# A change to a kernel

A Trainium2 kernel in raw Bass. Each change is traced through the code before it is run; then its result is given, and at the end why.

## The inputs

From the reference program:

~~~python
D_MODEL = 1024
BATCH = 1
SEQ = 512
DEPTH = 1
PLE_DIM = 256
NSA_HEADS = 8
NSA_KV_GROUPS = 2
NSA_REP = NSA_HEADS // NSA_KV_GROUPS
NSA_HEAD_DIM = 64
NSA_WIDTH = NSA_HEADS * NSA_HEAD_DIM
CMP_BLOCK = 32
CMP_STRIDE = 16
SEL_BLOCK = 64
N_SEL = 16
WINDOW = 512
SEL_Q_CHUNK = 16
MLA_HEADS = 8
Q_LORA = 256
KV_LORA = 128
QK_NOPE = 64
QK_ROPE = 32
V_DIM = 64
MLA_WIDTH = MLA_HEADS * V_DIM
ROPE_THETA = 10000.0
MAX_POS_OFFSET = 4096
D_FF = 2816
CONV_WIDTH = 3
Q_BLOCK = 128
EPS = 1e-6
NEG = -1e30
BIG = 1e9
IN_SIZES = (NSA_WIDTH, 6 * NSA_KV_GROUPS * NSA_HEAD_DIM, 3 * NSA_HEADS, Q_LORA, KV_LORA, QK_ROPE, 2 * D_MODEL)
N_IN = NSA_WIDTH + 6 * NSA_KV_GROUPS * NSA_HEAD_DIM + 3 * NSA_HEADS + Q_LORA + KV_LORA + QK_ROPE + 2 * D_MODEL
DEPTH_2 = 2
CHUNK = 64
N_A = DEPTH_2 // 2
N_B = DEPTH_2 - N_A
HGRN_EXPAND = 128
HGRN_HEADS = D_MODEL // 128
HGRN_FDIM = HGRN_HEADS * HGRN_EXPAND
HGRN_VDIM = D_MODEL // HGRN_HEADS
DIFF_HEADS = D_MODEL // 128
REL_BUCKETS = 32
def setup_inputs(seed=0):
    out = dict(first_inputs(seed))
    for name, value in second_inputs(seed + 1).items():
        if name != "x":
            out[name + "_2"] = value
    return out
def setup_inputs(seed=0):
    import zlib
    import numpy as np
    out = dict(_drawn_inputs(seed))
    spreads = {}
    factors = {'nsa_pos_k': 7.295,
     'nsa_ck_b1': 23.104,
     'nsa_cv_b1': 3.869,
     'mla_g_q': 3.298,
     'b_conv': 3.005,
     'b_norm_pre_2': 5.26,
     'b_norm_post_2': 2.934,
     'b_subln_2': 3.035}
    for name, (base, spread) in spreads.items():
        noise = np.random.default_rng([zlib.crc32(name.encode()), seed]).standard_normal(out[name].shape)
        drawn = base * np.exp(spread * noise) if base else spread * noise
        out[name] = jnp.asarray(drawn.astype(out[name].dtype))
    for name, factor in factors.items():
        out[name] = (out[name] * factor).astype(out[name].dtype)
    return out
~~~

## The kernel

This version passes the check below. Parts that the changes do not touch are left out, as marked.

~~~python
import math
from contextlib import ExitStack
import numpy as np
# ... lines 4 to 9 stand in the diff
ACT = mybir.ActivationFunctionType
AX_X = mybir.AxisListType.X
P = 128
T, D = 512, 1024
TT = T // P
KD = D // P
# ... lines 16 to 19 left out
CMP_L, CMP_S = 32, 16
# ... lines 21 to 24 left out
QK = NOPE + ROPE
O_KV = NH * DH
O_TOK = O_KV + 6 * G2 * DH
NTOK = 3 * NH + QL + KVL + ROPE
O_MERGE = O_TOK + NTOK
FF = 2816
NFF = FF // P
PLE = 256
THETA = 10000.0
HH = D // P
FF2 = 4 * D
NFF2 = FF2 // P
LEVELS = (1, 2, 4, 8, 16, 32, 64)
HW2 = T // 2
# ... lines 39 to 44 stand in the diff
TRI = 1280
def rel_segments():
    half = BUCKETS // 2
# ... lines 48 to 64 left out
    slots = []
# ... lines 66 to 101 left out
    for half in range(2):
# ... lines 103 to 131 left out
GROUPS = [("q", 4, "act"), ("kv01", 2, "act"), ("kv24", 2, "act"), ("kv35", 4, "vec"), ("tok", 8, "vec"),
# ... lines 133 to 135 left out
def group_table():
    at, by, out = 0, {"act": 0, "vec": 0, "conv": 0}, {}
    for name, n, reader in GROUPS:
        out[name] = (at, reader, by[reader])
        at += n
# ... lines 141 to 148 stand in the diff
    return u if u < U_DIFF else J_DIFF + (u - U_DIFF) // 2
def program(nc, t, out):
    with ExitStack() as ctx:
        ctx.enter_context(nc.allow_non_contiguous_dma(reason="a few hundred biases and positions, once"))
        def sb(name, shape, dt=F32):
            return ctx.enter_context(nc.sbuf_tensor(name, shape, dt))
        def sem(name):
# ... lines 156 to 166 stand in the diff
        small = sb("small", [P, 256])
        negh = sb("negh", [P, 8])
        lvmask = sb("lvmask", [P, len(LEVELS), HW2], U8)
        idmask = sb("idmask", [P, T], U8)
        def big(a, n):
            return BIG[:, a:a + n]
# ... lines 173 to 181 left out
        tok = big(14624, TT * NTOK).rearrange("p (t c) -> p t c", t=TT)
# ... lines 183 to 193 left out
        uT = BIG[:, :].rearrange("p (f t) -> p f t", t=T)
# ... lines 195 to 198 left out
        hQ, hF, hK = (big(4096 * i, 4096).rearrange("p (h t) -> p h t", h=HH) for i in range(3))
# ... lines 200 to 205 left out
        qp, ks = PB[:, 3584:4096], PB[:, 4096:4608]
        kst = PB[:, 4608:4608 + 384].rearrange("p (c k) -> p c k", c=3)
# ... lines 208 to 214 stand in the diff
        rbt = PB[0:2 * HH, 4480:4480 + BUCKETS]
        lamt = PB[:, 4608:4864].rearrange("p (a d) -> p a d", a=4)
        stage = PB[:, 0:5 * P].rearrange("p (a c) -> p a c", a=5)
# ... lines 218 to 224 stand in the diff
        pmin, psum_, prec = (small[:, a:a + 12].rearrange("p (b q) -> p b q", b=3) for a in (40, 52, 64))
# ... lines 226 to 238 left out
        C_GAIN = {"mix": 0, "ffn": 8, "hgrn": 16, "mlp0": 24, "kv": 32, "dq": 40, "mlp1": 48}
        C_GQ, C_GKV, C_BCONV = 56, 58, 59
        NROW = 2 * FF // P
        C_CONV = C_BCONV + NROW
        CUT = 3 * NROW // 2
# ... lines 244 to 248 left out
        x_in, small_in, lam_in, rows_in, pos_in, p_in, sub_in = (sem(s) for s in (
            "x_in", "small_in", "lam_in", "rows_in", "pos_in", "p_in", "sub_in"))
        ring_full = [sem(f"ring_full{i}") for i in range(RING)]
        ring_used = sem("ring_used")
        consts = sem("consts")
        pool_chain, vec_chain, act_chain = sem("pool_chain"), sem("vec_chain"), sem("act_chain")
        cols_psum, cols_ready = sem("cols_psum"), sem("cols_ready")
        ss_ready, rstd_ready, xn_ready = sem("ss_ready"), sem("rstd_ready"), sem("xn_ready")
        tp_full, ht_act, ht_vec = sem("tp_full"), sem("ht_act"), sem("ht_vec")
# ... lines 258 to 263 stand in the diff
        trig_arg, trig_ready, gates_ready = sem("trig_arg"), sem("trig_ready"), sem("gates_ready")
        hid_psum, hid_ready, kvc_psum, kvc_ready = (sem(s) for s in ("hid_psum", "hid_ready", "kvc_psum", "kvc_ready"))
        cs_psum, cs_shift, cs_exp, cs_prob, pc_psum, pc_ready = (sem(s) for s in (
            "cs_psum", "cs_shift", "cs_exp", "cs_prob", "pc_psum", "pc_ready"))
        s_full, p_biased, p_exp, p_scaled = (sem(s) for s in ("s_full", "p_biased", "p_exp", "p_scaled"))
        pt_psum, pt_act, pt_vec, pv_done, o_evac = (sem(s) for s in ("pt_psum", "pt_act", "pt_vec", "pv_done", "o_evac"))
        mq_psum, mq_copied, mk_copied, mtok_done = (sem(s) for s in ("mq_psum", "mq_copied", "mk_copied", "mtok_done"))
        mt_psum, mt_evac = sem("mt_psum"), sem("mt_evac")
        conv_act, conv_vec, gelu_ready, u_ready = (sem(s) for s in ("conv_act", "conv_vec", "gelu_ready", "u_ready"))
        ps_free["conv"] = conv_vec
        pt_in_psum, ple_pt, gate_psum, gate_ready, eg_ready = (sem(s) for s in (
            "pt_in_psum", "ple_pt", "gate_psum", "gate_ready", "eg_ready"))
        relu_ready = sem("relu_ready")
        lv_ready, lv_psum, lv_masked, hs_ready = (sem(s) for s in ("lv_ready", "lv_psum", "lv_masked", "hs_ready"))
        kst_psum, kst_ready, kvs_psum, state_ready = (sem(s) for s in ("kst_psum", "kst_ready", "kvs_psum", "state_ready"))
        ho_psum, ho_ss, ho_r, on_ready, ot_psum, ot_evac = (sem(s) for s in (
            "ho_psum", "ho_ss", "ho_r", "on_ready", "ot_psum", "ot_evac"))
        rel_out, rel_in, hgz = sem("rel_out"), sem("rel_in"), sem("hgz")
        vec_lam, act_lam, merged = sem("vec_lam"), sem("act_lam"), sem("merged")
# ... lines 283 to 292 stand in the diff
            def __call__(self, ins):
                self.n += 1
                ins.then_inc(self.s, 1)
            def settle(self):
# ... lines 297 to 314 stand in the diff
            elif name == "nsa_ck_w1":
                n_used += 1
# ... lines 317 to 319 left out
            elif name in ("w_uq", "w_ukv"):
                slot_free.append((mq_psum, TT))
            elif name == "ple":
# ... lines 323 to 338 stand in the diff
        @block.gpsimd
        def _(pool):
# ... lines 341 to 471 left out
            norm(5)
# ... lines 473 to 478 stand in the diff
            resid(5)
            norm(6)
            resid(6)
        @block.scalar
        def _(act):
# ... lines 484 to 493 left out
            for j in range(3):
                for lo, hi in ((j * NROW, min((j + 1) * NROW, CUT)), (max(j * NROW, CUT), (j + 1) * NROW)):
                    if lo >= hi:
                        continue
                    part, r0 = (1, lo) if lo < CUT else (2, lo - CUT)
                    src = t["w_conv"][0][j].rearrange("(r c) -> r c", c=P)[lo - j * NROW:hi - j * NROW, :]
                    act.dma_start(stage[r0:r0 + hi - lo, part, :], src).then_inc(rows_in, 16)
            for j, name in enumerate(("nsa_pos_k", "nsa_pos_v")):
                for g2 in range(G2):
# ... lines 503 to 508 stand in the diff
                kind = NORMS[n]
                if kind != "raw":
                    k = n if n < 2 else n - 1
                    for tt in range(TT):
# ... lines 513 to 518 left out
                        a.activation(XN[:, tt, :], X[:, tt, :], ACT.Square, scale=float(D) ** -0.5,
# ... lines 520 to 539 stand in the diff
                    act.wait_ge(*((eg_ready, 2 * (tt + 1)) if r == 2 else (y_full, 4 * r + tt + 1)))
                    if r:
                        act.wait_ge(yr_ready, 4 * r)
                    for h in range(1 if r == 2 else 2):
                        if n + h:
                            act.wait_ge(yss_ready, n + h)
                        src, dst = (gate[:, tt, :], PB[:, 2048:3072]) if r == 2 else \
# ... lines 547 to 578 left out
            def head_out(base, h):
# ... lines 580 to 586 left out
                for tt in range(TT):
                    if i or tt:
                        act.wait_ge(ho_ss, 4 * i + tt)
                    a.activation(junk[:, :], bank[6][:, tt * P:(tt + 1) * P],
                                 ACT.Square, scale=float(P) ** -0.5,
# ... lines 592 to 598 stand in the diff
            for i, dst in enumerate((kcT, vcT)):
                evac("kv01", i, dst).then_inc(ps_free["act"], 1)
            for i, dst in enumerate((ksT, kwT)):
                evac("kv24", i, dst).then_inc(ps_free["act"], 1)
# ... lines 603 to 605 left out
            a.activation(gates[:, :, :], tok[:, :, 0:3 * NH], ACT.Sigmoid).then_inc(gates_ready, 1)
# ... lines 607 to 653 left out
            for j in range(NFF):
                if j >= 2:
                    act.wait_ge(u_ready, j - 1)
                for s in range(2):
                    f = s * NFF + j
                    wait_group("up", 2 * j + s)
# ... lines 660 to 672 stand in the diff
                    a.activation(gate[:, tt, h * HALF:(h + 1) * HALF], bank[2 * tt + h][:, :],
                                 ACT.Sigmoid).then_inc(gate_ready, 1)
            resid(2)
# ... lines 676 to 687 stand in the diff
                    act.wait_ge(kvs_psum, h)
# ... lines 689 to 694 stand in the diff
                for f in range(NFF2):
                    n = base + f
                    if n >= 2:
# ... lines 698 to 711 stand in the diff
            exp(U_DIFF)
            exp(U_DIFF + 1)
            for h in range(HH + 2):
# ... lines 715 to 720 left out
                if 1 <= h <= HH:
# ... lines 722 to 727 stand in the diff
            resid(6)
        @block.vector
        def _(vec):
            chain = Chain(vec, vec_chain)
            v = nc.vector
            def norm(n):
                kind = NORMS[n]
                if kind != "raw":
                    k = n if n < 2 else n - 1
                    for tt in range(TT):
# ... lines 738 to 756 stand in the diff
                    vec.wait_ge(yr_ready, 4 * r + tt + 1)
                    for h in range(2):
# ... lines 759 to 761 left out
                        src = gate[:, tt, h * HALF:(h + 1) * HALF] if r == 2 else bank[2 * tt + h][:, :]
# ... lines 763 to 813 left out
                v.tensor_copy(vsw[:, tt, :, :].rearrange("p j c -> p (j c)"), b[:, 0:256]).then_inc(ps_free["vec"], 1)
# ... lines 815 to 818 left out
                v.tensor_copy(tok[:, tt, 256 * s:256 * s + n], b[:, 0:n]).then_inc(ps_free["vec"], 1)
# ... lines 820 to 937 left out
                    v.tensor_tensor(mergedT[:, f, :], b[:, :], gm[:, f, :], ALU.mult).then_inc(ps_free["vec"], 1)
                else:
                    tmp = mtmp2[:, f % 2, :]
                    v.tensor_tensor(tmp, b[:, :], gm[:, KD + f, :], ALU.mult).then_inc(ps_free["vec"], 1)
# ... lines 942 to 946 left out
            for j in range(NFF):
                for s in range(2):
                    f = s * NFF + j
                    b = wait_group("up", 2 * j + s)
                    vec.wait_ge(conv_act, 2 * j + s + 1)
                    y = cv[:, j % 2, s, :]
                    for tap, sh in ((1, 1), (0, 2)):
                        ins = v.scalar_tensor_tensor(out=y[:, sh:T], in0=b[:, 0:T - sh], scalar=tapcol(tap, f),
                                                     in1=y[:, sh:T], op0=ALU.mult, op1=ALU.add)
                        if tap:
                            chain(ins)
# ... lines 958 to 968 stand in the diff
                    sl = gate[:, tt, h * HALF:(h + 1) * HALF]
# ... lines 970 to 979 stand in the diff
                i = base + h
                on = on_d if base else on_h
# ... lines 982 to 995 left out
            for h in range(HH):
# ... lines 997 to 1041 left out
                v.tensor_tensor(ks, hK[:, h, :], sfx, ALU.mult).then_inc(hs_ready, 1)
# ... lines 1043 to 1045 left out
                for c in range(1, 3):
                    vec.wait_ge(state_ready, 3 * h + c)
                    v.scalar_tensor_tensor(out=state[:, c, :], in0=state[:, c - 1, :],
# ... lines 1049 to 1054 stand in the diff
                    n = NFF2 * l + f
# ... lines 1056 to 1069 stand in the diff
            for m in range(2 * HH):
                chain(v.memset(bias_master(m)[0:DH, T - DH:T], MASKED))
# ... lines 1072 to 1074 left out
            for h in range(HH + 1):
# ... lines 1076 to 1094 left out
                if h + 1 < HH:
# ... lines 1096 to 1101 stand in the diff
            resid(6)
        @block.tensor
        def _(pe):
# ... lines 1105 to 1112 stand in the diff
                    pe.wait_ge(ps_free[GT[name][1]], GT[name][2] + i - 3)
                elif i == 0:
                    for e in ("act", "vec"):
                        before = sum(c for nm, c, r in GROUPS if r == e and GT[nm][0] < n)
# ... lines 1117 to 1125 stand in the diff
                else:
# ... lines 1127 to 1139 stand in the diff
                        s = slot(name, i // 2)
                        w = s.rearrange("p (k c) -> p k c", k=KD)
                    b = group(name, i)
                    for k in range(KD):
                        lhs = w[:, k, (i % 2) * P:(i % 2 + 1) * P] if weights is None else weights(s, i, k)
                        ins = m.matmul(b[:, :], lhs, x[:, k, :], start=(k == 0), stop=(k == KD - 1))
                    ins.then_inc(ps_full, 1)
            def token_major(name, i, cols, x, si):
                s = slot(name, si)[:, 0:KD * cols].rearrange("p (k c) -> p k c", k=KD)
                for tt in range(TT):
                    b = group(name, i + tt)
                    for k in range(KD):
# ... lines 1152 to 1157 stand in the diff
                    for j in range(2):
                        k = 2 * i + j
                        for tt in range(TT):
                            for h in range(2):
                                ins = m.matmul(bank[2 * tt + h][:, :], x[:, k, tt * P:(tt + 1) * P],
                                               s[:, j * D + h * HALF:j * D + (h + 1) * HALF],
                                               start=(k == 0), stop=(k == nk - 1))
                            if k == nk - 1:
                                ins.then_inc(s_last, 1)
                    if i < nk // 2 - 1:
                        ins.then_inc(ring_used, 1)
# ... lines 1169 to 1334 left out
            for i in range(16):
# ... lines 1336 to 1344 left out
                ins.then_inc(ps_full, 1)
# ... lines 1346 to 1361 stand in the diff
                for tt in range(TT):
# ... lines 1363 to 1369 stand in the diff
                for h in range(2):
# ... lines 1371 to 1373 left out
                ins.then_inc(y_full, 1)
            def head_turn(base, h):
                pe.wait_ge(on_ready, base + h + 1)
                if base + h:
                    pe.wait_ge(ot_evac, base + h)
                for tt in range(TT):
# ... lines 1380 to 1391 stand in the diff
            for h in range(HH):
# ... lines 1393 to 1422 left out
                for c in range(TT):
                    dst = bank[6][:, c * P:(c + 1) * P]
                    m.matmul(dst, sacc[:, h % 2, c * P:(c + 1) * P], hI[:, c, h * P:(h + 1) * P], start=True,
                             stop=(c == 0))
                    if c:
                        pe.wait_ge(state_ready, 3 * h + c)
                        ins = m.matmul(dst, qp[:, c * P:(c + 1) * P], state[:, c - 1, :], start=False, stop=True)
# ... lines 1430 to 1448 stand in the diff
                h, mm = divmod(i, 2)
# ... lines 1450 to 1453 left out
            for h in range(HH + 2):
# ... lines 1455 to 1460 left out
                if 1 <= h <= HH:
# ... lines 1462 to 1465 left out
                    for qt in range(TT):
                        for kt in range(qt + 1):
                            ins = m.matmul(bank[6][:, qt * P:(qt + 1) * P], pt(j, kt)[:, (qt - kt) * P:(qt - kt + 1) * P],
                                           dV[:, kt, (h - 1) * P:h * P], start=(kt == 0), stop=(kt == qt))
                    ins.then_inc(pv_done, 1)
# ... lines 1471 to 1477 stand in the diff
_INS = ['x', 'p', 'positions', 'g_pre_mix', 'w_in', 'nsa_pos_k', 'nsa_pos_v', 'nsa_ck_w1', 'nsa_ck_b1', 'nsa_ck_w2',
# ... lines 1479 to 1483 left out
def kernel(**inputs):
# ... lines 1485 to 1488 left out
    for name in _INS:
        a = np.ascontiguousarray(inputs[name])
        arrays[f"in_{name}_dram"] = a
        args.append(nc.dram_tensor(f"in_{name}_dram", a.shape, mybir.dt.from_np(a.dtype), kind="ExternalInput").ap())
# ... lines 1493 to 1496 left out
~~~

## The check

Each version is built for the chip and then run in the instruction-level simulator with its race detector on. The run must end, and the outputs must be finite and agree with the reference within bounds. A version can fail by a data race, a semaphore race, a deadlock, NaN or inf, wrong values, a read of memory that it has not written, or a refusal by the build. The simulator fills memory that was never written with NaN and refuses most reads of bytes that still belong to an earlier tile.

## Change 1, to the kernel above

~~~diff
--- before.py
+++ after.py
@@ -4,6 +4,7 @@
 import concourse.bass as bass
 from concourse import mybir
 F32 = mybir.dt.float32
+F32R = mybir.dt.float32r
 I32 = mybir.dt.int32
 U8 = mybir.dt.uint8
 ALU = mybir.AluOpType
@@ -39,6 +40,7 @@
 BUCKETS, MAXDIST = 32, 128
 LAM_INIT = 0.8 - 0.6 * math.exp(-0.3 * 1)
 RING, SLOT = 5, 2048
+RAW, HL = 2, 3
 HALF = D // 2
 QOFF = {3: 0, 2: 512, 0: 896, 1: 1024}
 QORDER = (3, 2, 0, 1)
@@ -141,8 +143,11 @@
         by[reader] += n
     return out
 GT = group_table()
+NEXT = (None, "up", "ple_gate", "hq", "up0", "dk", "up1")
 NORMS = ("mix", "ffn", "raw", "hgrn", "mlp0", "kvq", "mlp1")
+ROWS = {"w_o": KD, "down": NFF, "ple_gate": KD, "h_out": KD, "down0": NFF2, "d_out": KD, "down1": NFF2}
 UNITS_NSA, UNITS_MLA, UNITS_DIFF = 2 * NH, MH, 2 * HH
+TOKEN_MAJOR = ("hi", "hg", "dv")
 J_MLA, J_DIFF = UNITS_NSA, UNITS_NSA + UNITS_MLA
 U_DIFF = J_DIFF
 def job_of(u):
@@ -156,11 +161,21 @@
             return ctx.enter_context(nc.semaphore(name))
         bank = [ctx.enter_context(nc.psum_tensor(f"bank{i}", [P, 512], F32)) for i in range(8)]
         X = sb("X", [P, TT, D])
-        HT = sb("HT", [P, KD, T])
-        ring = sb("ring", [P, RING, SLOT])
         BIG = sb("BIG", [P, 8 * 2048])
-        GM = sb("GM", [P, 8192])
-        PB = sb("PB", [P, 5 * TRI])
+        with ExitStack() as first:
+            def sb1(name, shape):
+                return first.enter_context(nc.sbuf_tensor(name, shape, F32))
+            HT = sb1("HT", [P, KD, T])
+            GM = sb1("GM", [P, 8192])
+            PB = sb1("PB", [P, 5 * TRI])
+            ring = sb1("ring", [P, RING, SLOT])
+        HXh = sb("HXh", [P, KD, T], F32R)
+        HX2h = sb("HX2h", [P, KD, T], F32R)
+        HXl = sb("HXl", [P, KD, T], F32R)
+        HX2l = sb("HX2l", [P, KD, T], F32R)
+        sb("pb_rest", [P, 5 * TRI - KD * T])
+        raw = sb("raw", [P, RAW, SLOT])
+        WHL = sb("WHL", [P, HL, 2, D], F32R)
         GB = sb("GB", [P, D])
         ident = sb("ident", [P, P])
         cols = sb("cols", [P, 300])
@@ -208,7 +223,6 @@
         state = PB[:, 4992:4992 + 384].rearrange("p (c k) -> p c k", c=3)
         dK, dQ = (big(4096 * i, 4096).rearrange("p (h t) -> p h t", h=HH) for i in range(2))
         dV = big(8192, 4096).rearrange("p (t d) -> p t d", t=TT)
-        HT2 = GM[:, 0:4096].rearrange("p (k t) -> p k t", k=KD)
         on_h, on_d = (x.rearrange("p (b t c) -> p b t c", b=2, t=TT) for x in (PB[:, 5376:6400], GM[:, 0:1024]))
         subg = sb("subg", [P, 2, P])
         vec16 = PB[0:2 * HH, 3 * TRI:3 * TRI + 640]
@@ -218,7 +232,7 @@
         junk = sb("junk", [P, P])
         rel_dram = nc.dram_tensor("rel_dram", [2 * HH, P, 641], F32)
         def bias_master(m):
-            return GM[:, 4096 + 512 * m:4608 + 512 * m] if m < 8 else big(12288 + 512 * (m - 8), 512)
+            return GM[:, 512 * m:512 * (m + 1)] if m >= 8 else big(12288 + 512 * m, 512)
         ss, rstd = small[:, 0:4], small[:, 4:8]
         yss, yms, yr = small[:, 8:16], small[:, 16:20], small[:, 20:24]
         mss, mr = small[:, 24:32], small[:, 32:40]
@@ -258,6 +272,8 @@
         y_full, yss_ready, yr_ready = sem("y_full"), sem("yss_ready"), sem("yr_ready")
         t_full, x_ready, gain_in = sem("t_full"), sem("x_ready"), sem("gain_in")
         ps_full = sem("ps_full")
+        w_hi, w_lo, x_hi, x_lo = sem("w_hi"), sem("w_lo"), sem("x_hi"), sem("x_lo")
+        dq_hi, dq_lo = sem("dq_hi"), sem("dq_lo")
         ps_free = {"act": sem("ps_free_act"), "vec": sem("ps_free_vec")}
         mss_ready, mr_ready, mtok_ready = sem("mss_ready"), sem("mr_ready"), sem("mtok_ready")
         mct_psum, mct_ready = sem("mct_psum"), sem("mct_ready")
@@ -283,10 +299,23 @@
         stored = sem("stored")
         slots = weight_slots(t)
         slot_at = {(name, i): n for n, (name, i, _) in enumerate(slots)}
-        full_after, added = [], [0] * RING
+        n0 = slot_at["up", 0]
+        def place(n):
+            return n % RING if n < n0 else (n - n0) % RAW
+        full_after, added, before, held = [], [0] * RING, [], {}
         for n, (_, _, parts) in enumerate(slots):
-            added[n % RING] += 16 * len(parts)
-            full_after.append(added[n % RING])
+            added[place(n)] += 16 * len(parts)
+            full_after.append(added[place(n)])
+            before.append(held.get(place(n)))
+            held[place(n)] = n
+            if n == n0 - 1:
+                under = [held[RAW + i] for i in range(HL)]
+        units, unit_at = [], {}
+        for n, (name, i, _) in enumerate(slots):
+            if n >= n0 and name != "ple":
+                for j in range(2):
+                    unit_at[name, 2 * i + j] = len(units)
+                    units.append((n, j))
         class Chain:
             def __init__(self, eng, s):
                 self.eng, self.s, self.n = eng, s, 0
@@ -297,18 +326,30 @@
                 self.eng.wait_ge(self.s, self.n)
         def ycount(r, tt):
             return 8 * r + 2 * tt - (tt if r == 2 else 4 if r > 2 else 0)
-        slot_free, n_used = [], 0
+        slot_free, unit_free, n_used = [], [], 0
         outs = {"w_o": (y_full, 4), "down": (y_full, 8), "ple_gate": (gate_psum, 4), "h_out": (y_full, 16),
                 "down0": (y_full, 20), "d_out": (y_full, 24), "down1": (y_full, 28)}
         for n, (name, i, _) in enumerate(slots):
             g0 = GT[name][0] if name in GT else None
-            if name in outs:
+            if n >= n0 and name != "ple":
+                for j in range(2):
+                    if name in outs and 2 * i + j == ROWS[name] - 1:
+                        unit_free.append(outs[name])
+                    elif name in outs or name in TOKEN_MAJOR and j == 0:
+                        n_used += 1
+                        unit_free.append((ring_used, n_used))
+                    elif name in TOKEN_MAJOR:
+                        unit_free.append((ps_full, g0 + 4 * (i + 1)))
+                    else:
+                        unit_free.append((ps_full, g0 + 2 * i + j + 1))
+                slot_free.append((w_lo, len(unit_free)))
+            elif name in outs:
                 if n + 1 < len(slots) and slots[n + 1][0] == name:
                     n_used += 1
                     slot_free.append((ring_used, n_used))
                 else:
                     slot_free.append(outs[name])
-            elif name in ("kv35", "tok", "hi", "hg", "dv"):
+            elif name in ("kv35", "tok"):
                 slot_free.append((ps_full, g0 + 4 * (i + 1)))
             elif name in ("br_nsa", "br_mla"):
                 slot_free.append((ps_full, GT["br"][0] + 8 * i + (8 if name == "br_mla" else 4)))
@@ -323,16 +364,31 @@
                 slot_free.append((y_full, 12))
             else:
                 slot_free.append((ps_full, g0 + 2 * (i + 1)))
+        last = len(slots)
+        n_units = sum(1 for n, _ in units if n < last)
+        def raw_unit(w):
+            n, j = units[w]
+            s = raw[:, place(n), :]
+            if slots[n][0] in ROWS or slots[n][0] in TOKEN_MAJOR:
+                return s[:, j * D:(j + 1) * D], lambda part: WHL[:, w % HL, part, :]
+            return s.rearrange("p (k a c) -> p k a c", k=KD, a=2)[:, :, j, :], \
+                lambda part: WHL[:, w % HL, part, :].rearrange("p (k c) -> p k c", k=KD)
+        def ht0(n):
+            return 8 * n - 4
+        x0, nx = {}, 0
+        for name in ("down", "h_out", "down0", "d_out", "down1"):
+            x0[name] = nx
+            nx += ROWS[name]
         block = ctx.enter_context(nc.Block())
         @block.sync
         def _(sp):
             sp.dma_start(X[:, :, :], t["x"][0].rearrange("(t p) d -> p t d", p=P)).then_inc(x_in, 16)
-            for n, (name, i, parts) in enumerate(slots):
-                if n >= RING:
-                    sp.wait_ge(*slot_free[n - RING])
-                s = ring[:, n % RING, :]
+            for n, (name, i, parts) in enumerate(slots[:last]):
+                if before[n] is not None:
+                    sp.wait_ge(*slot_free[before[n]])
+                s = ring[:, place(n), :] if n < n0 else raw[:, place(n), :]
                 for view, src in parts:
-                    sp.dma_start(view(s), src).then_inc(ring_full[n % RING], 16)
+                    sp.dma_start(view(s), src).then_inc(ring_full[place(n)], 16)
             sp.wait_ge(x_ready, 4 * len(NORMS))
             sp.dma_start(out[0].rearrange("(t p) d -> p t d", p=P), X[:, :, :]).then_inc(stored, 16)
             sp.wait_ge(stored, 16)
@@ -473,6 +529,8 @@
             pool.wait_ge(rel_out, 16)
             pool.wait_ge(tp_full, 8 * 6)
             for m in range(2 * HH):
+                if m == HH:
+                    pool.wait_ge(ps_full, GT["dv"][0] + 16)
                 src = bass.AP(rel_dram, m * P * 641 + P - 1, [[640, P], [1, T]])
                 pool.dma_start(bias_master(m), src).then_inc(rel_in, 16)
             head_stats(HH, HH)
@@ -503,6 +561,31 @@
                     act.dma_start(stage[0:CMP_L, 3 + j, g2 * DH:(g2 + 1) * DH], t[name][0]).then_inc(rows_in, 16)
             def copy(dst, src, **k):
                 return a.activation(dst, src, ACT.Copy, **k)
+            done = [0]
+            def split(w):
+                while done[0] <= min(w, n_units - 1):
+                    u = done[0]
+                    act.wait_ge(ring_full[place(units[u][0])], full_after[units[u][0]])
+                    act.wait_ge(*(unit_free[u - HL] if u >= HL else slot_free[under[u]]))
+                    src, dst = raw_unit(u)
+                    copy(dst(0), src).then_inc(w_hi, 1)
+                    done[0] += 1
+            def rows_split(name, x, ready):
+                nk, w = ROWS[name], unit_at[name, 0]
+                def high(k):
+                    act.wait_ge(*ready(k))
+                    if k >= KD:
+                        act.wait_ge(*unit_free[w + k - KD])
+                    copy(HXh[:, k % KD, :], x[:, k, :]).then_inc(x_hi, 1)
+                for k in range(4):
+                    high(k)
+                    if k == 1:
+                        split(w + 2)
+                for k in range(nk):
+                    if k + 4 < nk:
+                        high(k + 4)
+                    if k < nk - 1:
+                        split(w + k + HL)
             def wait_group(name, i):
                 act.wait_ge(ps_full, GT[name][0] + i + 1)
             def norm(n):
@@ -520,20 +603,24 @@
                                      accum_out=ss[:, tt:tt + 1]).then_inc(ss_ready, 1)
                 if n == 0:
                     act.wait_ge(cols_ready, 1)
-                for kt in range(0, KD, 2):
+                    for kt in range(0, KD, 2):
+                        act.wait_ge(tp_full, kt + 1)
+                        c = C_GAIN[kind] + kt
+                        copy(HT[:, kt, :], bank[4 + kt % 4][:, :], scale=cols[:, c:c + 1]).then_inc(ht_act, 1)
+                    return
+                split(unit_at[NEXT[n], 0] + 1)
+                for kt in range(KD):
                     act.wait_ge(tp_full, 8 * n + kt + 1)
                     src = bank[4 + kt % 4][:, :]
                     if kind == "raw":
-                        copy(HT[:, kt, :], src).then_inc(ht_act, 1)
-                    elif kind == "kvq":
-                        copy(HT[:, kt, :], src, scale=cols[:, C_GAIN["kv"] + kt:C_GAIN["kv"] + kt + 1]) \
-                            .then_inc(act_chain, 1)
-                        chain.n += 1
-                        copy(HT2[:, kt, :], src, scale=cols[:, C_GAIN["dq"] + kt:C_GAIN["dq"] + kt + 1]) \
-                            .then_inc(ht_act, 1)
-                    else:
-                        c = C_GAIN[kind] + kt
-                        copy(HT[:, kt, :], src, scale=cols[:, c:c + 1]).then_inc(ht_act, 1)
+                        copy(HXh[:, kt, :], src).then_inc(ht_act, 1)
+                        continue
+                    c = C_GAIN["kv" if kind == "kvq" else kind] + kt
+                    copy(HXh[:, kt, :], src, scale=cols[:, c:c + 1]).then_inc(ht_act, 1)
+                    if kind == "kvq":
+                        c = C_GAIN["dq"] + kt
+                        copy(HX2h[:, kt, :], src, scale=cols[:, c:c + 1]).then_inc(dq_hi, 1)
+                split(unit_at[NEXT[n], 0] + 2)
             def resid(r):
                 for tt in range(TT):
                     n = ycount(r, tt)
@@ -592,7 +679,7 @@
                                  accum_out=oss[:, i % 2, tt:tt + 1]).then_inc(ho_ss, 1)
             def head_evac(base, h):
                 act.wait_ge(ot_psum, base + h + 1)
-                copy(HT[:, h, :], bank[7][:, :]).then_inc(ot_evac, 1)
+                copy((dQ if base else hQ)[:, h, :], bank[7][:, :]).then_inc(ot_evac, 1)
             norm(0)
             for r in range(R4):
                 evac("q", r, qT[:, r, :], scale=-(DH ** -0.5)).then_inc(ps_free["act"], 1)
@@ -660,13 +747,18 @@
                     a.activation(cv[:, j % 2, s, :], bank[(GT["up"][0] + 2 * j + s) % 4][:, :], ACT.Identity,
                                  bias=cols[:, C_BCONV + f:C_BCONV + f + 1],
                                  scale=tapcol(2, f)).then_inc(conv_act, 1)
+                    if f < 2 * NFF - 1:
+                        split(unit_at["up", 2 * j + s] + HL)
                 act.wait_ge(conv_vec, 2 * j + 1)
                 a.activation(cv[:, j % 2, 2, :], cv[:, j % 2, 0, :], ACT.Gelu_apprx_tanh).then_inc(gelu_ready, 1)
+            rows_split("down", uT, lambda k: (u_ready, k + 1))
             resid(1)
             norm(2)
             for k in range(2):
                 act.wait_ge(pt_in_psum, k + 1)
                 copy(pT[:, k, :], bank[k][:, :]).then_inc(ple_pt, 1)
+            for k in range(KD - 1):
+                split(unit_at["ple_gate", k] + HL)
             for tt in range(TT):
                 act.wait_ge(gate_psum, tt + 1)
                 for h in range(2):
@@ -676,12 +768,20 @@
             norm(3)
             for h in range(HH):
                 evac("hq", h, hQ[:, h, :], ACT.Silu).then_inc(ps_free["act"], 1)
+                split(unit_at["hq", h] + HL)
             for h in range(HH):
                 chain(evac("hf", h, hF[:, h, :], ACT.Sigmoid))
                 evac("hf", h, hK[:, h, :], ACT.Sigmoid, scale=-1.0).then_inc(ps_free["act"], 1)
+                split(unit_at["hf", h] + HL)
+            for i in range(8):
+                split(unit_at["hi", i] + HL)
             for i in range(16):
                 s, tt = divmod(i, TT)
+                if tt == 0:
+                    split(unit_at["hg", 2 * s] + HL)
                 evac("hg", i, hG[:, tt, 256 * s:256 * (s + 1)], ACT.Silu).then_inc(ps_free["act"], 1)
+                if tt == TT - 1:
+                    split(unit_at["hg", 2 * s + 1] + HL)
             for h in range(HH):
                 act.wait_ge(kst_psum, h + 1)
                 if h:
@@ -689,6 +789,7 @@
                 copy(kst[:, :, :].rearrange("p c k -> p (c k)"), bank[4][:, 0:384]).then_inc(kst_ready, 1)
                 head_out(0, h)
                 head_evac(0, h)
+            rows_split("h_out", hQ, lambda k: (ot_evac, k + 1))
             resid(3)
             def mlp(name, l):
                 base = NFF2 * l
@@ -698,14 +799,21 @@
                         act.wait_ge(u_ready, NFF + n - 1)
                     evac(name, f, PB[:, 3072 + 512 * (n % 2):3584 + 512 * (n % 2)], ACT.Relu) \
                         .then_inc(ps_free["act"], 1)
+                    if f < NFF2 - 1:
+                        split(unit_at[name, f] + HL)
+                rows_split(f"down{l}", uT, lambda k: (u_ready, NFF + NFF2 * l + k + 1))
             norm(4)
             mlp("up0", 0)
             resid(4)
             norm(5)
             for h in range(HH):
                 evac("dk", h, dK[:, h, :]).then_inc(ps_free["act"], 1)
+                split(unit_at["dk", h] + HL)
+            for i in range(8):
+                split(unit_at["dv", i] + HL)
             for h in range(HH):
                 evac("dq", h, dQ[:, h, :], scale=-(DH ** -0.5)).then_inc(ps_free["act"], 1)
+                split(unit_at["dq", h] + HL)
             act.wait_ge(lam_in, 32)
             act.wait_ge(vec_lam, 1)
             a.activation(lam[:, 2:4], lam[:, 0:2], ACT.Exp).then_inc(act_lam, 1)
@@ -722,6 +830,7 @@
                     head_out(HH, h - 1)
                 if h >= 2:
                     head_evac(HH, h - 2)
+            rows_split("d_out", dQ, lambda k: (ot_evac, HH + k + 1))
             resid(5)
             norm(6)
             mlp("up1", 1)
@@ -738,19 +847,54 @@
                         vec.wait_ge(rstd_ready, 4 * k + tt + 1)
                         v.tensor_scalar(XN[:, tt, :], X[:, tt, :], rstd[:, tt:tt + 1], None,
                                         ALU.mult).then_inc(xn_ready, 1)
-                for kt in range(1, KD, 2):
-                    vec.wait_ge(tp_full, 8 * n + kt + 1)
+                if n == 0:
+                    for kt in range(1, KD, 2):
+                        vec.wait_ge(tp_full, kt + 1)
+                        c = C_GAIN[kind] + kt
+                        v.tensor_scalar(HT[:, kt, :], bank[4 + kt % 4][:, :], cols[:, c:c + 1], None,
+                                        ALU.mult).then_inc(ht_vec, 1)
+                    return
+                split(unit_at[NEXT[n], 0] + 1)
+                for kt in range(KD):
+                    vec.wait_ge(ht_act, ht0(n) + kt + 1)
                     src = bank[4 + kt % 4][:, :]
+                    high = HXh[:, kt, :].bitcast(F32)
                     if kind == "raw":
-                        v.tensor_copy(HT[:, kt, :], src).then_inc(ht_vec, 1)
-                    elif kind == "kvq":
-                        c = C_GAIN["kv"] + kt
-                        chain(v.tensor_scalar(HT[:, kt, :], src, cols[:, c:c + 1], None, ALU.mult))
+                        v.tensor_tensor(HXl[:, kt, :], src, high, ALU.subtract).then_inc(ht_vec, 1)
+                        continue
+                    c = C_GAIN["kv" if kind == "kvq" else kind] + kt
+                    v.scalar_tensor_tensor(out=HXl[:, kt, :], in0=src, scalar=cols[:, c:c + 1], in1=high,
+                                           op0=ALU.mult, op1=ALU.subtract).then_inc(ht_vec, 1)
+                    if kind == "kvq":
+                        vec.wait_ge(dq_hi, kt + 1)
                         c = C_GAIN["dq"] + kt
-                        v.tensor_scalar(HT2[:, kt, :], src, cols[:, c:c + 1], None, ALU.mult).then_inc(ht_vec, 1)
-                    else:
-                        c = C_GAIN[kind] + kt
-                        v.tensor_scalar(HT[:, kt, :], src, cols[:, c:c + 1], None, ALU.mult).then_inc(ht_vec, 1)
+                        v.scalar_tensor_tensor(out=HX2l[:, kt, :], in0=src, scalar=cols[:, c:c + 1],
+                                               in1=HX2h[:, kt, :].bitcast(F32), op0=ALU.mult,
+                                               op1=ALU.subtract).then_inc(dq_lo, 1)
+                split(unit_at[NEXT[n], 0] + 2)
+            done = [0]
+            def split(w):
+                while done[0] <= min(w, n_units - 1):
+                    u = done[0]
+                    vec.wait_ge(w_hi, u + 1)
+                    src, dst = raw_unit(u)
+                    v.tensor_tensor(dst(1), src, dst(0).bitcast(F32), ALU.subtract).then_inc(w_lo, 1)
+                    done[0] += 1
+            def rows_split(name, x):
+                nk, w = ROWS[name], unit_at[name, 0]
+                def low(k):
+                    vec.wait_ge(x_hi, x0[name] + k + 1)
+                    v.tensor_tensor(HXl[:, k % KD, :], x[:, k, :], HXh[:, k % KD, :].bitcast(F32),
+                                    ALU.subtract).then_inc(x_lo, 1)
+                for k in range(4):
+                    low(k)
+                    if k == 1:
+                        split(w + 2)
+                for k in range(nk):
+                    if k + 4 < nk:
+                        low(k + 4)
+                    if k < nk - 1:
+                        split(w + k + HL)
             def resid(r):
                 vec.wait_ge(gain_in, 16 * (r + 1))
                 for tt in range(TT):
@@ -958,11 +1102,16 @@
                             chain.settle()
                         else:
                             ins.then_inc(conv_vec, 1)
+                    if f < 2 * NFF - 1:
+                        split(unit_at["up", 2 * j + s] + HL)
                 vec.wait_ge(conv_vec, 2 * j + 2)
                 vec.wait_ge(gelu_ready, j + 1)
                 v.tensor_tensor(uT[:, j, :], cv[:, j % 2, 2, :], cv[:, j % 2, 1, :], ALU.mult).then_inc(u_ready, 1)
+            rows_split("down", uT)
             resid(1)
             norm(2)
+            for k in range(KD - 1):
+                split(unit_at["ple_gate", k] + HL)
             for tt in range(TT):
                 vec.wait_ge(y_full, 8 + tt + 1)
                 for h in range(2):
@@ -970,10 +1119,19 @@
                     v.tensor_tensor(sl, bank[2 * tt + h][:, :], sl, ALU.mult).then_inc(eg_ready, 1)
             resid(2)
             norm(3)
+            for name in ("hq", "hf"):
+                for h in range(HH):
+                    split(unit_at[name, h] + HL)
             for i in range(16):
                 s, tt = divmod(i, TT)
+                if tt == 0:
+                    split(unit_at["hi", 2 * s] + HL)
                 b = wait_group("hi", i)
                 v.tensor_copy(hI[:, tt, 256 * s:256 * (s + 1)], b[:, 0:256]).then_inc(ps_free["vec"], 1)
+                if tt == TT - 1:
+                    split(unit_at["hi", 2 * s + 1] + HL)
+            for i in range(8):
+                split(unit_at["hg", i] + HL)
             vec.wait_ge(hgz, 1)
             chain(v.memset(klv[:, :, :], 0.0))
             def gated(base, h, gain, g):
@@ -1049,6 +1207,7 @@
                                            scalar=pfx[:, c * P + P - 1:c * P + P], in1=bank[5][:, c * P:(c + 1) * P],
                                            op0=ALU.mult, op1=ALU.add).then_inc(state_ready, 1)
                 gated(0, h, subg[:, 0, :], hG[:, :, h * P:(h + 1) * P])
+            rows_split("h_out", hQ)
             resid(3)
             def mlp(name, l):
                 for f in range(NFF2):
@@ -1056,14 +1215,25 @@
                     vec.wait_ge(ps_free["act"], GT[name][2] + f + 1)
                     r = PB[:, 3072 + 512 * (n % 2):3584 + 512 * (n % 2)]
                     v.tensor_tensor(uT[:, f, :], r, r, ALU.mult).then_inc(u_ready, 1)
+                    if f < NFF2 - 1:
+                        split(unit_at[name, f] + HL)
+                rows_split(f"down{l}", uT)
             norm(4)
             mlp("up0", 0)
             resid(4)
             norm(5)
+            for h in range(HH):
+                split(unit_at["dk", h] + HL)
             for i in range(16):
                 s, tt = divmod(i, TT)
+                if tt == 0:
+                    split(unit_at["dv", 2 * s] + HL)
                 b = wait_group("dv", i)
                 v.tensor_copy(dV[:, tt, 256 * s:256 * (s + 1)], b[:, 0:256]).then_inc(ps_free["vec"], 1)
+                if tt == TT - 1:
+                    split(unit_at["dv", 2 * s + 1] + HL)
+            for h in range(HH):
+                split(unit_at["dq", h] + HL)
             vec.wait_ge(act_lam, 1)
             chain(v.tensor_scalar(lam[:, 4:5], lam[:, 3:4], lam[:, 2:3], -LAM_INIT, ALU.subtract, ALU.add))
             vec.wait_ge(rel_in, 16 * 2 * HH)
@@ -1096,6 +1266,7 @@
                     biased(u + 3, bias_master(2 * h + 3))
                 if h:
                     gated(HH, h - 1, subg[:, 1, :], None)
+            rows_split("d_out", dQ)
             resid(5)
             norm(6)
             mlp("up1", 1)
@@ -1105,8 +1276,12 @@
             m = nc.tensor
             def slot(name, i=0):
                 n = slot_at[name, i]
-                pe.wait_ge(ring_full[n % RING], full_after[n])
-                return ring[:, n % RING, :]
+                pe.wait_ge(ring_full[place(n)], full_after[n])
+                return ring[:, place(n), :] if n < n0 else raw[:, place(n), :]
+            def unit(name, i):
+                w = unit_at[name, i]
+                pe.wait_ge(w_lo, w + 1)
+                return WHL[:, w % HL, 0, :], WHL[:, w % HL, 1, :]
             def group(name, i):
                 n = GT[name][0] + i
                 if i >= 4:
@@ -1117,9 +1292,11 @@
                         if before:
                             pe.wait_ge(ps_free[e], before)
                 return bank[n % 4]
-            def ht_ready(n):
-                pe.wait_ge(ht_act, 4 * (n + 1))
-                pe.wait_ge(ht_vec, 4 * (n + 1))
+            def x_wait(n, k):
+                if n == 5.5:
+                    pe.wait_ge(dq_lo, k + 1)
+                elif n is not None:
+                    pe.wait_ge(ht_vec, ht0(n) + k + 1)
             def norm(n):
                 if NORMS[n] == "raw":
                     pe.wait_ge(x_ready, 4 * n)
@@ -1127,13 +1304,17 @@
                     pe.wait_ge(xn_ready, 4 * ((n if n < 2 else n - 1) + 1))
                 src = X if NORMS[n] == "raw" else XN
                 for kt in range(KD):
-                    if kt >= 4:
-                        pe.wait_ge((ht_act, ht_vec)[kt % 2], 4 * n + (kt - 4) // 2 + 1)
+                    if kt >= 4 and n == 0:
+                        pe.wait_ge((ht_act, ht_vec)[kt % 2], (kt - 4) // 2 + 1)
+                    elif kt >= 4:
+                        x_wait(5.5 if n == 5 else n, kt - 4)
                     for tt in range(TT):
                         ins = m.transpose(bank[4 + kt % 4][:, tt * P:(tt + 1) * P], src[:, tt, kt * P:(kt + 1) * P],
                                           ident[:, :])
                     ins.then_inc(tp_full, 1)
-                ht_ready(n)
+                if n == 0:
+                    pe.wait_ge(ht_act, 4)
+                    pe.wait_ge(ht_vec, 4)
             def feature_major(name, n, x, weights=None):
                 for i in range(n):
                     if i % 2 == 0:
@@ -1152,6 +1333,51 @@
                         ins = m.matmul(b[:, 0:cols], x[:, k, tt * P:(tt + 1) * P], s[:, k, :], start=(k == 0),
                                        stop=(k == KD - 1))
                     ins.then_inc(ps_full, 1)
+            def split_features(name, n, norm=None, x=(HXh, HXl)):
+                for i in range(n):
+                    wh, wl = (w.rearrange("p (k c) -> p k c", k=KD) for w in unit(name, i))
+                    b = group(name, i)
+                    for k in range(KD):
+                        if i == 0:
+                            x_wait(norm, k)
+                        m.matmul(b[:, :], wh[:, k, :], x[0][:, k, :], start=(k == 0), stop=False)
+                        m.matmul(b[:, :], wh[:, k, :], x[1][:, k, :], start=False, stop=False)
+                        ins = m.matmul(b[:, :], wl[:, k, :], x[0][:, k, :], start=False, stop=(k == KD - 1))
+                    ins.then_inc(ps_full, 1)
+            def split_tokens(name):
+                for s in range(D // 256):
+                    for half in range(2):
+                        wh, wl = (w.rearrange("p (k c) -> p k c", k=KD // 2) for w in unit(name, 2 * s + half))
+                        for tt in range(TT):
+                            b = group(name, 4 * s + tt) if half == 0 else bank[(GT[name][0] + 4 * s + tt) % 4]
+                            for k in range(KD // 2):
+                                xh, xl = (x[:, half * KD // 2 + k, tt * P:(tt + 1) * P] for x in (HXh, HXl))
+                                first, end = half + k == 0, half == 1 and k == KD // 2 - 1
+                                m.matmul(b[:, 0:256], xh, wh[:, k, :], start=first, stop=False)
+                                m.matmul(b[:, 0:256], xh, wl[:, k, :], start=False, stop=False)
+                                ins = m.matmul(b[:, 0:256], xl, wh[:, k, :], start=False, stop=end)
+                            if half == 1:
+                                ins.then_inc(ps_full, 1)
+                            elif tt == TT - 1:
+                                ins.then_inc(ring_used, 1)
+            def split_rows(name, s_last, norm=None):
+                nk = ROWS[name]
+                for k in range(nk):
+                    wh, wl = unit(name, k)
+                    if norm is None:
+                        pe.wait_ge(x_lo, x0[name] + k + 1)
+                    elif k == 0:
+                        x_wait(norm, KD - 1)
+                    for tt in range(TT):
+                        xh, xl = (x[:, k % KD, tt * P:(tt + 1) * P] for x in (HXh, HXl))
+                        for i, (x, w) in enumerate(((xh, wh), (xh, wl), (xl, wh))):
+                            for h in range(2):
+                                ins = m.matmul(bank[2 * tt + h][:, :], x, w[:, h * HALF:(h + 1) * HALF],
+                                               start=(k == 0 and i == 0), stop=(k == nk - 1 and i == 2))
+                        if k == nk - 1:
+                            ins.then_inc(s_last, 1)
+                    if k < nk - 1:
+                        ins.then_inc(ring_used, 1)
             def rows_out(name, nk, x, s_last):
                 for i in range(nk // 2):
                     s = slot(name, i)
@@ -1346,16 +1572,10 @@
             pe.wait_ge(merged, KD)
             rows_out("w_o", KD, mergedT, y_full)
             norm(1)
-            for j in range(NFF):
-                w = slot("up", j).rearrange("p (k a c) -> p k a c", k=KD, a=2)
-                for i in (2 * j, 2 * j + 1):
-                    b = group("up", i)
-                    for k in range(KD):
-                        ins = m.matmul(b[:, :], w[:, k, i % 2, :], HT[:, k, :], start=(k == 0), stop=(k == KD - 1))
-                    ins.then_inc(ps_full, 1)
+            split_features("up", 2 * NFF, 1)
             pe.wait_ge(conv_vec, 2 * NFF)
             pe.wait_ge(u_ready, NFF)
-            rows_out("down", NFF, uT, y_full)
+            split_rows("down", y_full)
             norm(2)
             pe.wait_ge(p_in, 16)
             for k in range(2):
@@ -1363,7 +1583,7 @@
                     ins = m.transpose(bank[k][:, tt * P:(tt + 1) * P], ptok[:, tt, k * P:(k + 1) * P], ident[:, :])
                 ins.then_inc(pt_in_psum, 1)
             pe.wait_ge(ple_pt, 2)
-            rows_out("ple_gate", KD, HT, gate_psum)
+            split_rows("ple_gate", gate_psum, 2)
             s = slot("ple")
             for tt in range(TT):
                 pe.wait_ge(gate_ready, 2 * (tt + 1))
@@ -1380,12 +1600,10 @@
                     ins = m.transpose(bank[7][:, tt * P:(tt + 1) * P], (on_d if base else on_h)[:, h % 2, tt, :], ident[:, :])
                 ins.then_inc(ot_psum, 1)
             norm(3)
-            feature_major("hq", 8, HT)
-            feature_major("hf", 8, HT)
-            for i in range(4):
-                token_major("hi", 4 * i, 256, HT, i)
-            for i in range(4):
-                token_major("hg", 4 * i, 256, HT, i)
+            split_features("hq", 8, 3)
+            split_features("hf", 8)
+            split_tokens("hi")
+            split_tokens("hg")
             pe.wait_ge(ps_free["act"], GT["hg"][2] + 16)
             pe.wait_ge(ps_free["vec"], GT["hi"][2] + 16)
             NL = len(LEVELS)
@@ -1430,19 +1648,18 @@
                 ins.then_inc(ho_psum, 1)
                 head_turn(0, h)
             pe.wait_ge(ot_evac, HH)
-            rows_out("h_out", KD, HT, y_full)
+            split_rows("h_out", y_full)
             def mlp(l):
                 norm(4 + 2 * l)
-                feature_major(f"up{l}", NFF2, HT)
+                split_features(f"up{l}", NFF2, 4 + 2 * l)
                 pe.wait_ge(ps_free["act"], GT[f"up{l}"][2] + NFF2)
                 pe.wait_ge(u_ready, NFF + NFF2 * (l + 1))
-                rows_out(f"down{l}", NFF2, uT, y_full)
+                split_rows(f"down{l}", y_full)
             mlp(0)
             norm(5)
-            feature_major("dk", 8, HT)
-            for i in range(4):
-                token_major("dv", 4 * i, 256, HT, i)
-            feature_major("dq", 8, HT2)
+            split_features("dk", 8, 5)
+            split_tokens("dv")
+            split_features("dq", 8, 5.5, (HX2h, HX2l))
             pe.wait_ge(ps_free["act"], GT["dq"][2] + 8)
             pe.wait_ge(ps_free["vec"], GT["dv"][2] + 16)
             def diff_scores(i):
@@ -1471,7 +1688,7 @@
                 if h >= 2:
                     head_turn(HH, h - 2)
             pe.wait_ge(ot_evac, 2 * HH)
-            rows_out("d_out", KD, HT, y_full)
+            split_rows("d_out", y_full)
             mlp(1)
 def build(nc, names, tensors, out):
     program(nc, dict(zip(names, tensors)), out)
~~~

### Trace

1. The hunks in order.
- New names: F32R, RAW=2, HL=3, NEXT, ROWS, TOKEN_MAJOR.
- SBUF: HT, GM, PB and ring are allocated and released. HXh, HX2h, HXl, HX2l, pb_rest, raw and WHL are allocated over the same bytes.
- HT2 goes. `bias_master` swaps halves.
- Semaphores added: w_hi, w_lo, x_hi, x_lo, dq_hi, dq_lo.
- Slots get `place`, `before`, `under`, and units of half a slot. The free tables and the sync loader are rewritten.
- Pool waits before bias 8.
- ScalarE and VectorE gain `split` and `rows_split`, and a new norm with high and low parts. `head_evac` writes hQ or dQ.
- TensorE gains `unit`, `x_wait`, `split_features`, `split_tokens` and `split_rows`.

2. Overlay in fp32 words per partition. The old set is HT 4096 + GM 8192 + PB 6400 + ring 10240 = 28928. The new set is 4×4096 + 2304 + 4096 + 6144 = 28928. HXh lies on HT, HX2h on GM[0:4096], HXl on GM[4096:8192], HX2l on PB[0:4096], raw on ring slots 0 and 1, and WHL slot i (2048 words) on ring slot 2+i. Growth is nil.

3. Is the first write over the old ring ordered? At `n == n0 - 1`, `under` is `held[2], held[3], held[4]`. ScalarE waits `slot_free[under[u]]` for units 0, 1, 2. The loader waits `slot_free[before[n]]`, and `before[n0]` is the old holder of place 0. `full_after` keeps counting on the same semaphore. The handover is ordered.

4. Unit layout. "up" was read as `(k a c)` with `i % 2`, and `raw_unit` uses the same view. "hq" was read as k by 256 with `(i % 2) * P`, which is the same bytes. Token-major half j is words 1024j onward, hence k 4j to 4j+3, matching `half * KD // 2 + k`. Row names take `j * D`. All agree.

5. Unit cycle. ScalarE waits DMA and `unit_free[u-3]`, copies, and increments w_hi. VectorE waits w_hi u+1, subtracts, and increments w_lo. TensorE waits w_lo. The raw slot is reloaded after `(w_lo, len(unit_free))`, taken after both halves are appended. For "up" unit 3, the wait is ps_full g0+1, which group 0 gives. In the last trip f=43 skips. The preceding call split unit 42+3=45, which is down unit 1, and needs only up unit 42 freed. Down unit 2 comes in `rows_split` by `split(w + 2)`, after all up groups. No cycle.

6. Does "hi" deadlock? At s=1, VectorE calls `split(hi 2+3)`. ScalarE splits that after ring_used from half 0 of s=1. TensorE half 0 waits for VectorE to free groups 0 to 3, already evacuated. After tt=3, `split(hi 3+3)` waits ps_full for s=1, which half 1 gives. "hg" mirrors this with ScalarE as reader. At s=3 "hi" reaches hg units 1 and 2, which ScalarE splits in its loop of eight. "dv" is the same. It closes.

7. "ple" takes a raw slot but no unit. hq slot 0 follows in the other place and waits for ple_gate units 6 and 7. `split(ple_gate 6 + 3)` reaches hq unit 1, inside hq slot 0. hq slot 1 waits (y_full, 12), and its unit 2 is split only at the end of norm(3), after those ple products. No cycle.

8. `rows_split`: `high(k)` for k≥8 waits `unit_free[w+k-8]`, so TensorE has finished row k-8 before HXh[k%8] changes; the low part follows x_hi. x0 is 0, 22, 30, 62, 70, in execution order. For down, k=8 needs TensorE row 0, which needs w_lo 1 and x_lo 1, both given earlier. The last row gives y_full or gate_psum and no ring_used, matching the table.

9. Norm counts: ht_act is 4 after norm 0, then 8 each, so `ht0(n)=8n-4`. At n=1, kt=0 the wait is 5, right. TensorE reuses bank 4 at kt=4 after ht_vec `ht0+1`, and VectorE followed ScalarE, so both readers are done. At n=5 it waits dq_lo, after both low reads and dq_hi.

10. PSUM at norm 5: ScalarE does HXh with `.then_inc(ht_act, 1)` and then reads the same `src` again for HX2h. VectorE is released by that ht_act and reads the same bank for HXl. Is there a line between them? `vec.wait_ge(dq_hi, kt + 1)` stands after the first VectorE read, so nothing orders ScalarE's second read against it. The Trainium skill (PSUM) says that two engines on one bank and quadrant collide on silicon even when both only read. No byte is written by either, so it is not a value race in the usual sense. Whether the detector counts read against read is not shown.

11. The other accesses of that norm differ: for other kinds after norm 0 VectorE reads only after ScalarE's single read. TensorE writes are held by step 9. Step 10 is the only new unordered bank pair in the printed lines.

12. Bias buffers. m<8 go to BIG[12288:16384], loaded after tp_full 48. Norm 5's transposes follow resid(4), so the down0 reads of uT are finished. dV ends at 12288. m≥8 lie on HXl and wait for `GT["dv"][0] + 16`, the last read of HXl before d_out. dq reads HX2h and HX2l. on_d lies on HX2h and is written after dq. VectorE writes HXl for d_out after its own bias reads.

13. HX2l covers PB[3840:4096], part of vec16. The mlp0 relu buffer PB[3072:4096] already overwrites those words before norm 5. The lines that fill vec16 are left out.

14. `head_evac` to hQ[h] comes after ot_psum for h, hence after head h's products; other heads use other columns. For d_out, dQ[h-2] is overwritten after scores and output of that head. `rows_split` waits ot_evac k+1, or 8+k+1.

15. `split_tokens` holds four groups in four separate banks across the halves, `start` only at half+k==0, so no flag clears another group's bits. `split_rows` starts each of eight banks once, on k=0 and i=0, and all eight are free: ple_gate waits ht_vec for kt=7 and ple_pt; mlp waits its readers.

16. Operands: both matmul operands are F32R, written as F32R by ScalarE or VectorE and read back by a bitcast of equal size. VectorE takes one PSUM input at most. Three products hh, hl, lh drop only low×low. Positions of gate, cv and hG are left out.

17. Weighing. Ordering of weights, activations and overlay closes everywhere it is printed. The riskiest new access is the double read in step 10: a hazard on silicon, but with no write in the pair, and the bank's next writer is held by `x_wait(5.5, kt - 4)`. The forecast is a pass, with a bank conflict as the main alternative.

Verdict before the run: it passes the check (chance of passing: 66 in 100).

### Result

The version failed with a data race.

~~~text
PsumBankConflict: PSUM bank conflict (core 0): DVE READ(bank4) and the earlier Activation READ(bank4) both use PSUM bank 4, partitions 0-31, and nothing orders them: the earlier instruction is Activation instruction #772 and engine DVE is only synchronized with Activation instructions through #771.
Prior Instruction I-3082 : ACT Activation out=[dt.float32r@HX2h_set:[[4096, 128], [1, 512]]] in=[dt.float32@bank4_set:[[512, 128], [1, 512]], 0, dt.float32@cols_set+40:[[300, 128], [1, 1]], 0] func=ActivationFunctionType.Copy  update:S[dq_hi]++1
Current Instruction I-6624 : DVE TensorScalarPtr wait:S[ht_act]>=37 out=[dt.float32r@HXl_set:[[4096, 128], [1, 512]]] in=[dt.float32@bank4_set:[[512, 128], [1, 512]], dt.float32@cols_set+32:[[300, 128], [1, 1]], dt.float32@HXh_set:[[4096, 128], [1, 512]]] op0=AluOpType.mult reverse0=False op1=AluOpType.subtract reverse1=False apply_transpose=False is_tensor_scalar_addr=False is_scalar_tensor_tensor=True is_tensor_tensor_scan=False negate_second_output=False  update:S[ht_vec]++1
~~~

## Trying a fix

Step 10 found it: ScalarE's second read of bank4, I-3082, signals dq_hi, while VectorE's I-6624 waits only for ht_act>=37, that is `ht0(5) + 1`. The wait for dq_hi has to precede VectorE's first read of the bank.

~~~diff
--- before.py
+++ after.py
@@ -858,4 +858,6 @@
                 for kt in range(KD):
                     vec.wait_ge(ht_act, ht0(n) + kt + 1)
+                    if kind == "kvq":
+                        vec.wait_ge(dq_hi, kt + 1)
                     src = bank[4 + kt % 4][:, :]
                     high = HXh[:, kt, :].bitcast(F32)
@@ -867,5 +869,4 @@
                                            op0=ALU.mult, op1=ALU.subtract).then_inc(ht_vec, 1)
                     if kind == "kvq":
-                        vec.wait_ge(dq_hi, kt + 1)
                         c = C_GAIN["dq"] + kt
                         v.scalar_tensor_tensor(out=HX2l[:, kt, :], in0=src, scalar=cols[:, c:c + 1],
~~~

Both VectorE reads now follow both ScalarE reads for every kt, and TensorE's reuse of the bank still waits for dq_lo. ScalarE's copy for dq_hi needs nothing from VectorE, so no cycle forms; counts and space stay as they were. The remaining risk is a second fault behind the first, most likely where HX2l covers part of vec16 or in the left-out lines of the differential heads. Chance of passing: 76 in 100.

The patched version passed the check.

The run confirms that waiting for dq_hi before VectorE's first read cures the conflict; the patched version was not run on a chip. In norm 5 it gives up the overlap of ScalarE's second copy with VectorE's first read. "needs nothing from VectorE" is false: every transpose of norm 5 waits for VectorE's xn_ready, and from kt=4 that copy follows a transpose held by dq_lo for kt-4. The first is given before VectorE's loop over kt, and the second belongs to an earlier kt, so no cycle forms. No second fault appeared.

## Why change 1 failed

The rule is on the Trainium skill's PSUM page: two engines may not use one bank and 32-partition quadrant at once, reads against reads included.

The kernel before the change also read the bank twice for each kt of "kvq", but ScalarE took even kt and VectorE odd kt. With `bank[4 + kt % 4]`, each bank had a single reading engine.

A chip would be exposed too: the page reports status 1004 and mostly wrong data for overlapping readers.

The trace in hindsight. Step 10 found the exact pair and quoted the misplaced wait, then discounted it: "it is not a value race in the usual sense. Whether the detector counts read against read is not shown." The rule that the step itself cited includes two readers, so the absence of a write could not excuse the pair.

Step 17 repeated the error. It took comfort from "no write in the pair" and from the protected next writer, which is a different hazard, and then forecast a pass. A pair that the program leaves unordered should have decided the verdict as a failure. The patched version, which orders that pair, passed.

Step 2's 28928 words, step 5's unit 45, step 8's row offsets and step 9's `ht0(n)` hold on a recount. Step 8's "w_lo 1" is false: the first row of "down" is unit 44, so `unit` waits for w_lo 45. That count is also given earlier, so the step's conclusion stands. Step 11 is right that in the other norms after norm 0 VectorE reads only after ScalarE's single read.

To carry over. When a change makes ScalarE and VectorE both read one PSUM bank in the same quadrant, check that the second engine waits for the last read by the first, not merely for the result it needs. Count read against read by two engines in one bank and quadrant as a conflict when nothing orders them.
